# A change to a kernel

A Trainium2 kernel in raw Bass. Each change is traced through the code before it is run; then its result is given, and at the end why.

## The inputs

From the reference program:

~~~python
D_MODEL = 1024
BATCH = 1
SEQ = 2048
DEPTH = 1
N_MIXERS = 4
EPS = 1e-6
Q_BLOCK = 128
CHUNK = 64
ML_HEADS = 8
ML_DV = D_MODEL // ML_HEADS
ML_DQK = D_MODEL // (2 * ML_HEADS)
SB_HEADS = 16
SB_DH = D_MODEL // SB_HEADS
FX_HEADS = 16
FX_DH = D_MODEL // FX_HEADS
GLA_HEADS = 4
GLA_DK = D_MODEL // (2 * GLA_HEADS)
GLA_DV = D_MODEL // GLA_HEADS
GLA_RANK = 16
GLA_TAU = 16.0
D_FF = ((8 * D_MODEL + 3 * 256 - 1) // (3 * 256)) * 256
ML_IN = 2 * ML_HEADS * ML_DQK + 2 * ML_HEADS * ML_DV + 2 * ML_HEADS
SB_IN = 3 * SB_HEADS * SB_DH
FX_IN = 4 * FX_HEADS * FX_DH + FX_HEADS
GLA_IN = 2 * GLA_HEADS * GLA_DK + 2 * GLA_HEADS * GLA_DV + GLA_RANK
kernel_name = 'hybrid_mlstm_stickbreak_fox_gla_trunk'
_drawn_inputs = setup_inputs
def setup_inputs(seed: int = 0) -> dict:
    key = jax.random.key(seed)
    keys = jax.random.split(key, 26)
    f32 = jnp.float32
    def nrm(i, shape, scale):
        return jax.random.normal(keys[i], shape, f32) * scale
    n_ml = len(range(0, DEPTH, N_MIXERS))
    n_sb = len(range(1, DEPTH, N_MIXERS))
    n_fx = len(range(2, DEPTH, N_MIXERS))
    n_gla = len(range(3, DEPTH, N_MIXERS))
    d = D_MODEL
    ml_b_if = jnp.concatenate([
        jnp.broadcast_to(nrm(10, (n_ml, ML_HEADS), 0.1), (n_ml, ML_HEADS)),
        jnp.linspace(3.0, 6.0, ML_HEADS, dtype=f32)[None, :] + nrm(11, (n_ml, ML_HEADS), 0.1)], axis=-1)
    return {
        'x': nrm(0, (BATCH, SEQ, d), 1.0),
        'mix_norm_g': 1.0 + nrm(1, (DEPTH, d), 0.05),
        'ffn_norm_g': 1.0 + nrm(2, (DEPTH, d), 0.05),
        'ffn_w_gate': nrm(3, (DEPTH, d, D_FF), d ** -0.5),
        'ffn_w_up': nrm(4, (DEPTH, d, D_FF), d ** -0.5),
        'ffn_w_down': nrm(5, (DEPTH, D_FF, d), D_FF ** -0.5),
        'ml_w_in': nrm(6, (n_ml, d, ML_IN), d ** -0.5),
        'ml_b_if': ml_b_if,
        'ml_norm_g': 1.0 + nrm(7, (n_ml, ML_HEADS * ML_DV), 0.05),
        'ml_w_out': nrm(8, (n_ml, ML_HEADS * ML_DV, d), (ML_HEADS * ML_DV) ** -0.5),
        'sb_w_in': nrm(9, (n_sb, d, SB_IN), d ** -0.5),
        'sb_w_out': nrm(12, (n_sb, SB_HEADS * SB_DH, d), (SB_HEADS * SB_DH) ** -0.5),
        'fx_w_in': nrm(13, (n_fx, d, FX_IN), d ** -0.5),
        'fx_b_f': jnp.linspace(2.0, 5.0, FX_HEADS, dtype=f32)[None, :] + nrm(14, (n_fx, FX_HEADS), 0.1),
        'fx_q_norm_g': 1.0 + nrm(15, (n_fx, FX_DH), 0.05),
        'fx_k_norm_g': 1.0 + nrm(16, (n_fx, FX_DH), 0.05),
        'fx_w_out': nrm(17, (n_fx, FX_HEADS * FX_DH, d), (FX_HEADS * FX_DH) ** -0.5),
        'gla_w_in': nrm(18, (n_gla, d, GLA_IN), d ** -0.5),
        'gla_w_gate_up': nrm(19, (n_gla, GLA_RANK, GLA_HEADS * GLA_DK), GLA_RANK ** -0.5),
        'gla_b_gate': nrm(20, (n_gla, GLA_HEADS * GLA_DK), 0.1),
        'gla_norm_g': 1.0 + nrm(21, (n_gla, GLA_HEADS * GLA_DV), 0.05),
        'gla_w_out': nrm(22, (n_gla, GLA_HEADS * GLA_DV, d), (GLA_HEADS * GLA_DV) ** -0.5),
    }
def setup_inputs(seed=0):
    import zlib
    import numpy as np
    out = dict(_drawn_inputs(seed))
    spreads = {}
    factors = {}
    for name, (base, spread) in spreads.items():
        noise = np.random.default_rng([zlib.crc32(name.encode()), seed]).standard_normal(out[name].shape)
        drawn = base * np.exp(spread * noise) if base else spread * noise
        out[name] = jnp.asarray(drawn.astype(out[name].dtype))
    for name, factor in factors.items():
        out[name] = (out[name] * factor).astype(out[name].dtype)
    return out
~~~

## The kernel

This version passes the check below. Parts that the changes do not touch are left out, as marked.

~~~python
from contextlib import ExitStack
import concourse.bass as bass
from concourse import mybir
F32 = mybir.dt.float32
F32R = mybir.dt.float32r
BF16 = mybir.dt.bfloat16
ALU = mybir.AluOpType
ACT = mybir.ActivationFunctionType
AX_X = mybir.AxisListType.X
P = 128
D = 1024
SEQ = 2048
# ... lines 13 to 18 left out
HALVES = 2
TOK = SEQ // HALVES
TILES = TOK // P
NB = 512
TBS = TOK // NB
# ... lines 24 to 29 left out
GROUPS = FF // (2 * P)
# ... lines 31 to 34 left out
NE = 7 * GROUPS
# ... lines 36 to 53 left out
def down_load_of(kind, n):
    return next(i for i, (k, a, b, _) in enumerate(DOWN_LOADS) if k == kind and a <= n < b)
# ... lines 56 to 62 left out
def mlstm_layer(nc, x, mix_norm_g, ffn_norm_g, w_gate, w_up, w_down, w_in, b_if, norm_g, w_out, out):
    x_rows = x[0].rearrange("(t p) d -> t p d", p=P)
    out_rows = out[0].rearrange("(t p) d -> t p d", p=P)
# ... lines 66 to 70 left out
    with ExitStack() as ctx:
        def sem(name):
            return ctx.enter_context(nc.semaphore(name))
# ... lines 74 to 88 left out
        u_hi = place("u_hi", r_u, [P, TBS, KD, NB], F32R)
        u_lo = place("u_lo", r_u + 32 * KB, [P, TBS, KD, NB], F32R)
        r_v = region(TILES * HEADS * VW * 4)
        v1 = place("v1", r_v, [P, TILES, HEADS, VW], F32)
        res = place("res", r_v, [P, TILES, D], F32)
# ... lines 94 to 96 left out
        wo1 = [place("wo1_hi", r_q, [P, KD, NB], F32R), place("wo1_lo", r_q + 16 * KB, [P, KD, NB], F32R)]
# ... lines 98 to 102 left out
        x_in = [place(f"x_in{i}", at, [P, D], F32) for i, at in enumerate(x_at)]
        gain2 = place("gain2", r_a, [P, D], F32)
        xn2 = [place(f"xn2_{s}", r_a + 4 * KB * (s + 1), [P, D], F32) for s in range(2)]
        r_b = region(16 * KB)
        raw = [place(f"raw{s}", r_b + 8 * KB * s, [P, KD, 2 * P], F32) for s in range(2)]
        r_c = region(28 * KB + HEADS * VW * 4)
        cols = place("cols", r_c, [P, TOK], F32)
        negm = place("negm", r_c + 4 * KB, [P, TOK], F32R)
        wint = place("wint", r_c + 8 * KB, [P, TOK], F32R)
        t0 = place("t0", r_c + 12 * KB, [HEADS, TOK], F32)
        t1 = place("t1", r_c + 16 * KB, [HEADS, TOK], F32)
        t2 = place("t2", r_c + 20 * KB, [HEADS, TOK], F32)
        t3 = place("t3", r_c + 24 * KB, [HEADS, TOK], F32)
        t4 = place("t4", r_c + 28 * KB, [HEADS, TOK], F32)
        if_w = place("if_w", r_c + 12 * KB, [P, KD, P], F32R)
        raw_first = place("raw_first", r_c + 24 * KB, [P, KD, 2 * P], F32)
        v_st = place("v_st", r_c, [P, 2, NB], F32)
        dmat = place("dmat", r_c + 12 * KB, [P, HEADS, P], F32)
        hrow = place("hrow", r_c + 16 * KB, [P, HEADS, DV], F32)
        qkc = place("qkc", r_c + 20 * KB, [P, QK_BLOCKS, P], F32)
        kw = place("kw", r_c + 24 * KB, [P, HEADS, DQK], F32)
        qw = place("qw", r_c + 26 * KB, [P, 4, P], F32)
        num = place("num", r_c + 28 * KB, [P, HEADS, VW], F32)
        wo0 = [place("wo0_hi", r_c, [P, KD, NB], F32R), place("wo0_lo", r_c + 16 * KB, [P, KD, NB], F32R)]
        wo = [wo0, wo1]
        wo_raw = [place("wo0_raw", r_c + 16 * KB, [P, KD, NB], F32), place("wo1_raw", r_q + 16 * KB, [P, KD, NB], F32)]
        t23_op = place("t23_op", r_c, [P, 2, 2, 4, NB], F32R)
        t4_op = place("t4_op", r_v, [P, 4, 2, 4, P], F32R)
        raw_f = [[place(f"raw_f{f}{s}", (r_b if f == 0 else r_q + 24 * KB) + 4 * KB * s, [P, KD, P], F32)
                  for s in range(2)] for f in range(2)]
        ring_at = [r_b + 8 * KB, r_b + 12 * KB, r_a + 12 * KB, r_q, r_q + 4 * KB, r_q + 8 * KB, r_q + 12 * KB]
        ring = [place(f"ring{i}", at, [P, 2, NB], F32R) for i, at in enumerate(ring_at)]
        kept_at = [[r_v + (16 + 2 * i) * KB for i in range(7)],
                   [r_q + (16 + 2 * i) * KB for i in range(4)] + [r_a + 2 * KB * i for i in range(3)]]
        kept = [[place(f"kept{b}_{i}", at, [P, NB], F32) for i, at in enumerate(kept_at[b])] for b in range(2)]
        g_in = [place(f"g_in{i}", r_b + 2 * KB * i, [P, NB], F32) for i in range(4)]
        def blocks(name, *runs):
            ats = [at + 2 * KB * i for at, n in runs for i in range(n)]
            return [place(f"{name}_{n}", at, [P, NB], F32) for n, at in enumerate(ats)]
        down = {"B11": blocks("b11", (r_u, 4), (r_u + 32 * KB, 4), (r_u + 8 * KB, 3)),
                "B22": blocks("b22", (r_u + 14 * KB, 1), (r_u + 40 * KB, 4), (r_u + 16 * KB, 4), (r_u + 48 * KB, 2)),
                "B12": blocks("b12", (r_c, 11)),
                "B21": blocks("b21", (r_u + 52 * KB, 2), (r_u + 24 * KB, 4), (r_u + 56 * KB, 4), (r_c + 22 * KB, 1))}
        state = small("state", [P, 4, VW])
        colt = small("colt", [P, TILES, 72])
        ident = small("ident", [P, P])
        ident_b = small("ident_b", [P, P], BF16)
        pick = small("pick", [P, HEADS, P], F32R)
        mask = small("mask", [P, 4, P], BF16)
        not_first = small("not_first", [HEADS, TOK], BF16)
        if_raw = small("if_raw", [P, KD, 2 * HEADS])
        bias = small("bias", [P, 1])
        head_g = small("head_g", [P, HEADS])
        m_end = small("m_end", [HEADS, 1])
        m_prev = small("m_prev", [HEADS, TILES])
        nm_end = small("nm_end", [HEADS, TILES])
        dec = small("dec", [P, 4])
        nv = small("nv", [P, 2, 8])
        eps = small("eps", [P, 1])
        junk_at = region(2 * KB)
        junk = place("junk", junk_at, [P, D], BF16)
        t2_rows = place("t2_rows", junk_at, [P, NB], F32)
        hv = small("hv", [P, 10, HEADS])
        assert top[0] <= nc.sbuf_usable_end, (top[0], nc.sbuf_usable_end)
        pick_src = place("pick_src", r_q, [P, HEADS, P], F32)
        ps = ctx.enter_context(nc.psum_tensor("ps", [P, 8, NB], F32))
        ops_hbm = nc.dram_tensor("ops_hbm", [HALVES, 7, GROUPS, P, NB], F32, kind="Internal").ap()
        h_hbm = nc.dram_tensor("h_hbm", [SEQ // P, P, D], F32, kind="Internal").ap()
        def banks(b, n=1):
            return ps[:, b:b + n, :].rearrange("p b n -> p (b n)")
        EPS_SET, IDENT_SET, PICK_SET, CONST_SET = 1, 3, 6, 12
        x_loaded = [sem(f"x_loaded{s}") for s in range(7)]
        gain_loaded = sem("gain_loaded")
        if_loaded = sem("if_loaded")
        raw_loaded = [sem(f"raw_loaded{s}") for s in range(2)]
        wo_loaded = [sem(f"wo_loaded{s}") for s in range(2)]
        raw_f_loaded = [[sem(f"raw_f_loaded{f}{s}") for s in range(2)] for f in range(2)]
        down_loaded = [sem(f"down_loaded{i}") for i in range(len(DOWN_LOADS))]
        g_loaded = [sem(f"g_loaded{i}") for i in range(4)]
        ops_stored = [sem(f"ops_stored{b}") for b in range(2)]
        h_stored = [sem(f"h_stored{i}") for i in range(TILES)]
        res_loaded = [sem(f"res_loaded{s}") for s in range(4)]
        bias_loaded = sem("bias_loaded")
        out_stored = sem("out_stored")
        const_pool = sem("const_pool")
        const_dve = sem("const_dve")
        prep_done = sem("prep_done")
        pool_passed = sem("pool_passed")
        dve_passed = sem("dve_passed")
        sp_passed = sem("sp_passed")
        ssq_done = sem("ssq_done")
        var_done = sem("var_done")
        lnv_done = sem("lnv_done")
        rstd0_done = sem("rstd0_done")
        rstd_step = sem("rstd_step")
        xn_done = sem("xn_done")
        xt_done = sem("xt_done")
        uhi_done = sem("uhi_done")
        ulo_done = sem("ulo_done")
        split_hi = sem("split_hi")
        split_lo = sem("split_lo")
        if_hi_done = sem("if_hi_done")
        if_lo_done = sem("if_lo_done")
        if_done = sem("if_done")
        proj_done = sem("proj_done")
        qk_kept = sem("qk_kept")
        v_staged = sem("v_staged")
        vt_done = sem("vt_done")
        v_kept = sem("v_kept")
        gate_dve = sem("gate_dve")
        gate_act = sem("gate_act")
        colt_turned = sem("colt_turned")
        colt_kept = sem("colt_kept")
        qkc_ready = sem("qkc_ready")
        wint_spread = sem("wint_spread")
        darg_done = sem("darg_done")
        k_turned = sem("k_turned")
        dmat_done = sem("dmat_done")
        dec_done = sem("dec_done")
        qw_done = sem("qw_done")
        kw_done = sem("kw_done")
        s_done = sem("s_done")
        sd_done = sem("sd_done")
        upd_done = sem("upd_done")
        n_done = sem("n_done")
        num_kept = sem("num_kept")
        state_done = sem("state_done")
        sq_done = sem("sq_done")
        post_step = sem("post_step")
        hln_done = sem("hln_done")
        hrs_done = sem("hrs_done")
        h_done = sem("h_done")
        h_turned = sem("h_turned")
        ht_kept = sem("ht_kept")
        o_step = sem("o_step")
        o_gated = sem("o_gated")
        hg0_done = sem("hg0_done")
        hg1_done = sem("hg1_done")
        wohi_done = sem("wohi_done")
        wolo_done = sem("wolo_done")
        hghi_done = sem("hghi_done")
        hglo_done = sem("hglo_done")
        outp_done = sem("outp_done")
        res_added = sem("res_added")
        t_made = sem("t_made")
        turned2 = sem("turned2")
        op_hi_done = sem("op_hi_done")
        op_lo_done = sem("op_lo_done")
        w_summed = sem("w_summed")
        w_hi_done = sem("w_hi_done")
        w_lo_done = sem("w_lo_done")
        fed = sem("fed")
        kept_act = sem("kept_act")
        kept_dve = sem("kept_dve")
        t_summed = sem("t_summed")
        e_hi_done = sem("e_hi_done")
        ea_lo_done = sem("ea_lo_done")
        e_lo_done = sem("e_lo_done")
        drained = sem("drained")
        added = sem("added")
        quad_done = sem("quad_done")
        def past(count):
            return count + 1
        def start_at_one(engine, *counters):
            for counter in counters:
                engine.sem_inc(counter, 1)
        def tile_of(i):
# ... lines 270 to 322 left out
        def _(sp):
            def load_out(jj):
                for s in range(2):
                    rows = slice(4 * s, 4 * s + 4)
                    sp.dma_start(wo_raw[jj][:, rows, :], w_out_k[:, rows, NB * jj:NB * jj + NB])\
                        .then_inc(wo_loaded[s], 16)
            def load_pair(p, s):
                sp.dma_start(raw[s][:, :, :], w_in_k[:, :, bass.ds(p * 2 * P, 2 * P)]).then_inc(raw_loaded[s], 16)
            def load_feed(n, f, s):
                w = w_gate_k if s == 0 else w_up_k
                sp.dma_start(raw_f[f][s][:, :, :], w[:, :, bass.ds(n * (2 * P) + f * P, P)])\
                    .then_inc(raw_f_loaded[f][s], 16)
            for h in range(HALVES):
                def load_x(hh, i):
                    slot, _ = x_slot(hh, i)
                    sp.dma_start(x_in[slot][:, :], x_rows[hh * TILES + i]).then_inc(x_loaded[slot], 16)
                def load_gain1():
                    sp.dma_start(gain1[:, :], mix_norm_g[0:1, :].partition_broadcast(P)).then_inc(gain_loaded, 16)
                def load_first():
                    sp.dma_start(raw_first[:, :, :], w_in_k[:, :, 0:2 * P]).then_inc(raw_loaded[0], 16)
                if h == 0:
# ... lines 344 to 346 left out
                        load_x(0, i)
                    load_first()
                    for i in range(4, 7):
                        load_x(0, i)
                    sp.wait_ge(xt_done, past(1))
                    load_x(0, 7)
                sp.wait_ge(if_lo_done, past(h))
                sp.dma_start(if_raw[:, :, :], w_in_k[:, :, BLOCKS * P:BLOCKS * P + 2 * HEADS]).then_inc(if_loaded, 16)
                sp.wait_ge(drained, past(h * NE))
                load_pair(1, 1)
                with sp.Fori(1, VB // 4) as j:
                    for s in range(2):
                        sp.wait_ge(split_lo, past(h * SP_ + 4 * j + 2 * s - 2))
                        load_pair(2 * j + s, s)
                with sp.Fori(0, TILES) as c:
                    for s in range(2):
                        sp.wait_ge(split_lo, past(h * SP_ + 2 * c + (VB - 1 + s)))
                        sp.dma_start(raw[s][:, :, 0:P], w_in_k[:, :, bass.ds((QK_BLOCKS + s) * P + c * (2 * P), P)])\
                            .then_inc(raw_loaded[s], 16)
                for p in range(2):
                    sp.wait_ge(split_lo, past(h * SP_ + OB - 1 + p))
                    load_pair((BLOCKS - O_BLOCKS) // 2 + p, p)
                sp.wait_ge(h_turned, past(h * 8 + 8))
                load_out(0)
                for p in range(2, 4):
                    sp.wait_ge(split_lo, past(h * SP_ + OB + 2 * p - 2))
                    load_pair((BLOCKS - O_BLOCKS) // 2 + p, p % 2)
                sp.wait_ge(split_lo, past(h * SP_ + UNITS - 2))
                load_feed(0, 0, 0)
                load_feed(0, 0, 1)
                sp.wait_ge(proj_done, past(h * PJ + PJ))
                sp.dma_start(gain2[:, :], ffn_norm_g[0:1, :].partition_broadcast(P)).then_inc(gain_loaded, 16)
                sp.wait_ge(hglo_done, h * 8 + 8)
                load_out(1)
                sp.wait_ge(outp_done, past(h * 16 + 16))
                load_feed(0, 1, 0)
                load_feed(0, 1, 1)
                with sp.Fori(1, GROUPS) as n:
                    for f in range(2):
                        for s in range(2):
                            sp.wait_ge(w_lo_done, h * NF + n * 14 + (11 + 2 * f + s - 14))
                            load_feed(n, f, s)
                def load_down(i):
                    kind, a, b, _ = DOWN_LOADS[i]
                    cols_ = slice(NB, 2 * NB) if kind[2] == "2" else slice(0, NB)
                    for n in range(a, b):
                        sp.dma_start(down[kind][n][:, :], w_down_k[2 * n + (kind[1] == "2"), :, cols_])\
                            .then_inc(down_loaded[i], 16)
                def load_g(e):
                    if e >= 4:
                        sp.wait_ge(ea_lo_done, past(h * NE + e - 3))
                    sp.dma_start(g_in[e % 4][:, :], ops_hbm[h, STORED.index(DRAIN[e // GROUPS]), e % GROUPS])\
                        .then_inc(g_loaded[e % 4], 16)
                for i, (_, _, _, after) in enumerate(DOWN_LOADS):
                    if i in LOAD_AT:
                        continue
                    sp.wait_ge(fed, h * NF + (NF - 14 + after))
                    load_down(i)
                    if i == 1:
                        sp.wait_ge(w_lo_done, h * NF + (NF - 2))
                        sp.wait_ge(ops_stored[0], h * 672 + 560)
                        sp.wait_ge(ops_stored[1], h * 560 + 448)
                        for e in range(4):
                            load_g(e)
                for e in range(4, NE):
                    if e == GROUPS - 2:
                        sp.wait_ge(ops_stored[1], h * 560 + 560)
                    if e == GROUPS - 1:
                        sp.wait_ge(ops_stored[0], h * 672 + 672)
                    load_g(e)
                    for i, at in LOAD_AT.items():
                        if at == e:
                            sp.wait_ge(fed, h * NF + NF)
                            load_down(i)
                    if h + 1 < HALVES and 30 <= e < 37:
                        load_x(h + 1, e - 30)
                        if e == 30:
                            load_gain1()
                    if h + 1 < HALVES and e == 60:
                        load_first()
# ... lines 427 to 432 stand in the diff
            nc.gpsimd.memset(ident[:, :], 0.0).then_inc(const_pool, 1)
            pool.wait_ge(const_pool, 2)
            nc.gpsimd.affine_select(out=ident[:, :], in_=ident[:, :], compare_op=ALU.not_equal, fill=1.0, base=0,
                                    pattern=[[-1, P]], channel_multiplier=1).then_inc(const_pool, 1)
            nc.gpsimd.memset(pick_src[:, :, :], 0.0).then_inc(const_pool, 1)
            for row in (0, 32):
                pool.wait_ge(const_pool, 4 + (1 if row else 0))
                nc.gpsimd.affine_select(out=pick_src[:, :, :], in_=pick_src[:, :, :], compare_op=ALU.not_equal,
                                        fill=1.0, base=-row, pattern=[[-1, HEADS], [0, P]], channel_multiplier=1)\
                    .then_inc(const_pool, 1)
            nc.gpsimd.memset(mask[:, :, :], 0.0).then_inc(const_pool, 1)
            nc.gpsimd.memset(not_first[:, :], 1.0).then_inc(const_pool, 1)
            nc.gpsimd.memset(m_end[:, :], 0.0).then_inc(const_pool, 1)
            nc.gpsimd.memset(state[:, :, :], 0.0).then_inc(const_pool, 1)
            pool.wait_ge(const_pool, 10)
            nc.gpsimd.affine_select(out=mask[:, :, :], in_=mask[:, :, :], compare_op=ALU.is_ge, fill=MASKED, base=0,
                                    pattern=[[0, 4], [1, P]], channel_multiplier=-1).then_inc(const_pool, 1)
            nc.gpsimd.memset(not_first[:, :].rearrange("p (c t) -> p c t", t=P)[:, :, 0:1], 0.0)\
                .then_inc(const_pool, 1)
            def clear_rows():
                nc.gpsimd.memset(if_w[:, :, :].bitcast(F32), 0.0).then_inc(prep_done, 1)
                nc.gpsimd.memset(cols[:, :], 0.0).then_inc(prep_done, 1)
                for tile in (negm, wint):
                    nc.gpsimd.memset(tile[:, :].bitcast(F32), 0.0).then_inc(prep_done, 1)
            def set_ones():
                nc.gpsimd.memset(v1[:, :, :, DV:VW], 1.0).then_inc(prep_done, 1)
            clear_rows()
            set_ones()
            for row, first in ((0, 0), (32, HEADS)):
                pool.dma_start(bias[row:row + HEADS, :], b_if[0, first:first + HEADS].rearrange("(p a) -> p a", a=1))\
                    .then_inc(bias_loaded, 16)
            pool.dma_start(head_g[:, :], norm_g[0].rearrange("(h p) -> p h", p=P),
                           allow_slow_non_contiguous=True).then_inc(bias_loaded, 16)
            for h in range(HALVES):
                def squares(c):
                    pool.wait_ge(num_kept, h * 16 + c * 2 + 2)
                    pool.wait_ge(h_turned, past(h * 8 + c))
                    nc.gpsimd.tensor_tensor(hrow[:, :, :], num[:, :, 0:DV], num[:, :, 0:DV], ALU.mult)\
                        .then_inc(sq_done, 1)
                with pool.Fori(0, TILES) as c:
                    squares(c)
                pool.wait_ge(hg1_done, past(h * 8 + 8))
                pool.sem_inc(pool_passed, 1)
                for q in range(4):
                    pool.dma_start(res[:, 2 * q:2 * q + 2, :],
                                   x_rows[bass.ds(h * TILES + 2 * q, 2)].rearrange("t p d -> p t d"))\
                        .then_inc(res_loaded[q], 16)
                for i in range(TILES):
                    pool.wait_ge(res_added, h * 16 + 8 + i + 1)
                    pool.sem_inc(pool_passed, 1)
                    pool.dma_start(h_hbm[h * TILES + i], res[:, i, :]).then_inc(h_stored[i], 16)
                def store_group(n, b, is_second=False):
                    base = h * (14 * GROUPS) + n * 14
                    for kind, kept_in, after in (("P1", 1, 3), ("P4", 5, 6), ("P5", 2, 10), ("P6", 0, 11), ("P7", 4, 12),
                                                 ("P2", 6, 13), ("P3", 3, 14)):
                        pool.wait_ge(kept_dve, base + after)
                        pool.sem_inc(pool_passed, 1)
                        pool.dma_start(ops_hbm[h, STORED.index(kind), bass.ds(n, 1)].rearrange("a p n -> (a p) n"),
                                       kept[b][kept_in][:, :]).then_inc(ops_stored[b], 16)
# ... lines 492 to 499 stand in the diff
                def store_out(first, half, after, rows=2):
                    cols_ = slice(half * NB, half * NB + NB)
                    for a, i in enumerate(range(first, first + 4, rows)):
                        pool.wait_ge(added, past(h * 16 + after + a + 1))
                        pool.sem_inc(pool_passed, 1)
                        pool.dma_start(out_rows[bass.ds(h * TILES + i, rows), :, cols_].rearrange("t p d -> p t d"),
                                       res[:, i:i + rows, cols_]).then_inc(out_stored, 16)
                store_out(0, 1, 6)
                store_out(4, 1, 8)
                store_out(0, 0, 10)
                if h + 1 < HALVES:
# ... lines 511 to 522 stand in the diff
                s = nv[:, i[1], :]
                nc.scalar.activation(junk, src, ACT.Square, accum_out=s[:, 0:1]).then_inc(ssq_done, 1)
                act.wait_ge(ssq_done, i[0] + 1)
                nc.scalar.activation(s[:, 2:3], s[:, 0:1], ACT.Ln, scale=1.0 / D, bias=eps[:, 0:1])\
                    .then_inc(lnv_done, 1)
                act.wait_ge(lnv_done, i[0] + 1)
                nc.scalar.activation(s[:, 3:4], s[:, 2:3], ACT.Exp, scale=-0.5).then_inc(rstd0_done, 1)
            def norm_hi(i, cols_, bank):
                act.wait_ge(xt_done, past(i + 1))
                t, now = cols_
                nc.scalar.copy(u_hi[:, t, :, now], banks(bank, 2).rearrange("p (k t) -> p k t", k=KD))\
                    .then_inc(uhi_done, 1)
            def split_block(h, b):
                act.wait_ge(proj_done, past(h * PJ + groups_until(max(0, b - 1))))
                s, at, n = raw_of(b)
                act.wait_ge(raw_loaded[s], h * (16 * RAW) + 16 * (n + 1))
                src = raw_first if b < 2 else raw[s]
                nc.scalar.copy(wp_hi[b % 2][:, :, :], src[:, :, at:at + P]).then_inc(split_hi, 1)
            def norm1_sum(h, i):
                slot, count = x_slot(h, i)
                act.wait_ge(x_loaded[slot], count)
                if i >= 2:
                    act.wait_ge(xn_done, h * XT + i - 1)
                norm_sum((h * XT + i, i % 2), x_in[slot][:, :], junk[:, :])
            def norm1_hi(h, i):
                norm_hi(h * TILES + i, tile_of(i), (0 if h else 4) + 2 * (i % 2))
            def split_beside(h, c, s):
                act.wait_ge(proj_done, past(h * PJ + c * 2 + (groups_until(VB) + 1 - s)))
                act.wait_ge(raw_loaded[s], h * (16 * RAW) + c * 16 + 16 * (RAW_VB + 2 - s))
                nc.scalar.copy(wp_hi[s][:, :, :], raw[s][:, :, 0:P]).then_inc(split_hi, 1)
            def split_out(h, jj, s):
                act.wait_ge(wo_loaded[s], h * 32 + 16 * (jj + 1))
                rows = slice(4 * s, 4 * s + 4)
                nc.scalar.copy(wo[jj][0][:, rows, :], wo_raw[jj][:, rows, :]).then_inc(wohi_done, 1)
            start_at_one(act, qk_kept, v_staged, ht_kept, o_gated)
            act.wait_ge(const_pool, EPS_SET)
            for h in range(HALVES):
                if h == 0:
                    nc.scalar.preload_act_table_set("natural_log_exp_and_others")
                    for i in range(TILES):
                        norm1_sum(0, i)
                        if i == 4:
                            split_block(0, 0)
                        if i == 6:
                            split_block(0, 1)
                        if i >= 1:
                            norm1_hi(0, i - 1)
                    norm1_hi(0, TILES - 1)
                else:
                    act.wait_ge(drained, past(h * NE))
                    split_block(h, 1)
                act.wait_ge(if_loaded, h * 16 + 16)
                act.wait_ge(prep_done, h * 5 + 1)
                nc.scalar.copy(if_w[:, :, :].rearrange("p k (a c) -> p k a c", c=32)[:, :, 0:2, 0:HEADS],
                               if_raw[:, :, :].rearrange("p k (a c) -> p k a c", a=2)).then_inc(if_hi_done, 1)
                def gate_part(b):
                    if b == 1:
                        act.wait_ge(gate_dve, h * 13 + 3)
                        nc.scalar.activation(t2[:, :], t2[:, :], ACT.Exp).then_inc(gate_act, 1)
                        act.wait_ge(gate_act, h * 7 + 1)
                        nc.scalar.activation(t2[:, :], t2[:, :], ACT.Ln, bias=1.0).then_inc(gate_act, 1)
                    if b == 3:
                        act.wait_ge(gate_dve, h * 13 + 8)
                        nc.scalar.activation(cols[64:64 + HEADS, :], t3[:, :], ACT.Exp, scale=-1.0)\
                            .then_inc(gate_act, 1)
                        nc.scalar.copy(negm[0:HEADS, :], t4[:, :]).then_inc(gate_act, 1)
                        act.wait_ge(gate_dve, h * 13 + 11)
                        nc.scalar.activation(t2[:, :], t2[:, :], ACT.Exp).then_inc(gate_act, 1)
                        nc.scalar.activation(cols[32:32 + HEADS, :], t0[:, :], ACT.Exp).then_inc(gate_act, 1)
                        act.wait_ge(gate_act, h * 7 + 5)
                        nc.scalar.copy(wint[0:HEADS, :], t2[:, :]).then_inc(gate_act, 1)
                def keep_qk(b, t, n):
                    act.wait_ge(proj_done, past(h * PJ + n + 1))
                    nc.scalar.mul(qk[:, b, t * NB:t * NB + NB], banks(2 * (b % 2) + t),
                                  1.0 if b < 4 else float(DQK) ** -0.5).then_inc(qk_kept, 1)
                act.wait_ge(const_dve, 1)
                keep_qk(0, 0, 0)
                keep_qk(1, 0, 1)
                keep_qk(0, 1, 2)
                split_block(h, 2)
# ... lines 603 to 654 left out
                def sigmoid_kept(j, bank):
                    sigmoid(j, bank, qk[:, bass.ds(j, 1), 0:NB].rearrange("p a n -> p (a n)"))
# ... lines 657 to 730 left out
                for i in range(TILES):
# ... lines 732 to 736 left out
                    norm_sum((h * XT + TILES + i, i % 2), res[:, i, :], xn2[i % 2][:, :])
# ... lines 738 to 750 left out
                def drain_hi(e):
                    n, kind = e % GROUPS, DRAIN[e // GROUPS]
                    act.wait_ge(g_loaded[e % 4], h * (16 * len(range(e % 4, NE, 4))) + 16 * (e // 4) + 16)
                    if e < 3:
                        act.wait_ge(fed, h * NF + (NF - 14 + 7 + e + 1))
                    else:
                        act.wait_ge(drained, past(h * NE + e - 2))
# ... lines 758 to 814 left out
                if h + 1 < HALVES:
                    nc.scalar.preload_act_table_set("natural_log_exp_and_others")
                for e in range(3, NE):
                    drain_hi(e)
                    if h + 1 < HALVES:
# ... lines 820 to 826 left out
        def _(dve):
# ... lines 828 to 855 left out
            def norm1_rows(h, i):
                if i == 0:
                    dve.wait_ge(gain_loaded, h * 32 + 16)
                    dve.sem_inc(dve_passed, 1)
# ... lines 860 to 872 left out
            start_at_one(dve, split_lo, if_lo_done, h_done, ulo_done, v_kept, state_done, sd_done, hg1_done,
                         ea_lo_done, e_lo_done, added)
# ... lines 875 to 877 left out
            for h in range(HALVES):
# ... lines 879 to 1055 left out
                def gate_heads(i, t, sig):
                    return nc.vector.scalar_tensor_tensor(
                        out=hg[:, i, t * NB:t * NB + NB].rearrange("p (c n) -> p c n", n=P),
# ... lines 1059 to 1066 left out
                def gate_first(head):
                    dve.wait_ge(o_gated, past(h * 16 + head + 1))
                    gate_heads(head, 0, qk[:, head, 0:NB]).then_inc(hg0_done, 1)
# ... lines 1070 to 1087 left out
                def add_out(a, i, jj):
# ... lines 1089 to 1091 left out
                    nc.vector.tensor_tensor(res[:, i, jj * NB:jj * NB + NB], banks(out_bank(a, jj)),
                                            res[:, i, jj * NB:jj * NB + NB], ALU.add).then_inc(res_added, 1)
# ... lines 1094 to 1134 left out
                def norm2_rows(i):
                    if i < 4:
                        dve.wait_ge(h_stored[i], h * 16 + 16)
                    dst = res[:, i, :] if i < 4 else xn2[i % 2][:, :]
                    norm_rows((h * XT + TILES + i, i % 2), res[:, i, :], gain2[:, :], dst)
                def make_t(i):
                    p = i - 4
                    made = h * 16 + 4 * p
                    first, second = res[:, p, 0:NB], res[:, p, NB:D]
                    now_first, now_second = xn2[i % 2][:, 0:NB], xn2[i % 2][:, NB:D]
# ... lines 1145 to 1218 left out
                def drain_lo(e):
                    drain_sum(e + 2)
                    dve.wait_ge(e_hi_done, h * (2 * NE) + 2 * e + 1)
                    nc.vector.tensor_tensor(ring[e % 3][:, 1, :], g_in[e % 4][:, :], ring[e % 3][:, 0, :].bitcast(F32),
                                            ALU.subtract).then_inc(ea_lo_done, 1)
                    dve.wait_ge(e_hi_done, h * (2 * NE) + 2 * e + 2)
# ... lines 1225 to 1229 left out
                def add_product(i):
# ... lines 1231 to 1233 left out
                    for j in range(4) if i == 6 else (0, 2):
                        if i == 6 and j < 3:
                            dve.wait_ge(quad_done, h * 3 + j + 1)
                        else:
                            dve.wait_ge(drained, past(h * NE + i * GROUPS + GROUPS))
# ... lines 1239 to 1241 left out
                        rows = res[:, first + j:first + j + n, half * NB:half * NB + NB]
                        nc.vector.tensor_tensor(rows, ps[:, bank + j:bank + j + n, :], rows, ALU.add).then_inc(added, 1)
# ... lines 1244 to 1294 left out
                for e in range(3, NE):
# ... lines 1296 to 1298 left out
                    if h + 1 < HALVES:
# ... lines 1300 to 1307 left out
        def _(pe):
            def three_passes(out_, steps):
                n = len(steps)
                for k, (wh, wl, mh, ml) in enumerate(steps):
# ... lines 1312 to 1329 left out
            start_at_one(pe, outp_done, h_turned, proj_done, xt_done, vt_done, drained)
            pe.wait_ge(const_pool, IDENT_SET)
            for h in range(HALVES):
# ... lines 1333 to 1350 left out
                else:
# ... lines 1352 to 1357 left out
                    pe.wait_ge(added, past(h * 16))
# ... lines 1359 to 1537 left out
                def turn_unit(n):
# ... lines 1539 to 1541 left out
                    if n < 4:
                        pe.wait_ge(xn_done, h * XT + TILES + n + 1)
                        turn_rows(res[:, n, :], bank, turned2)
# ... lines 1545 to 1548 left out
                    if part == 0:
                        turn_four(res[:, p, 0:NB], bank)
                        last = turn_four(rows[:, NB:D], bank + 1)
                    elif part == 1:
                        turn_four(t2_rows[:, :], bank)
                        last = turn_four(rows[:, 0:NB], bank + 1)
                    else:
                        last = turn_four(res[:, p, NB:D], bank)
# ... lines 1557 to 1621 left out
                def drain(e):
# ... lines 1623 to 1626 left out
                    pe.wait_ge(e_lo_done, past(h * NE + e + 1))
                    if n == 0 and i >= 2:
                        pe.wait_ge(added, past(h * 16 + 2 * i - 2))
                    fresh = kind in ("P1", "P5", "P2")
                    for j in range(4):
# ... lines 1632 to 1638 left out
                        if e == NE - 1 and j < 3:
                            last.then_inc(quad_done, 1)
                    last.then_inc(drained, 1)
                pe.wait_ge(kept_dve, h * (14 * GROUPS) + 14 * (GROUPS - 1))
                for e in range(NE):
                    if e == GROUPS:
                        pe.wait_ge(kept_dve, h * (14 * GROUPS) + 14 * GROUPS)
                    if h + 1 < HALVES and e >= TURN_AT:
                        if e == TURN_AT:
                            pe.wait_ge(added, past(h * 16 + 12))
# ... lines 1649 to 1653 left out
def kernel(**inputs):
# ... lines 1655 to 1664 left out
    for i, (shape, dtype) in enumerate(_OUTS):
# ... lines 1666 to 1671 left out
~~~

## The check

Each version is built for the chip and then run in the instruction-level simulator with its race detector on. The run must end, and the outputs must be finite and agree with the reference within bounds. A version can fail by a data race, a semaphore race, a deadlock, NaN or inf, wrong values, a read of memory that it has not written, or a refusal by the build. The simulator fills memory that was never written with NaN and refuses most reads of bytes that still belong to an earlier tile.

## Change 1, to the kernel above

~~~diff
--- before.py
+++ after.py
@@ -427,6 +427,10 @@
                     if h + 1 < HALVES and e == 72:
                         sp.wait_ge(xt_done, past((h + 1) * TILES + 1))
                         load_x(h + 1, 7)
+            for a, i in enumerate(range(4, TILES)):
+                sp.wait_ge(added, past((HALVES - 1) * 16 + 12 + a + 1))
+                sp.dma_start(out_rows[(HALVES - 1) * TILES + i, :, 0:NB], res[:, i, 0:NB]).then_inc(out_stored, 16)
+            sp.wait_ge(out_stored, HALVES * 160)
         @block.gpsimd
         def _(pool):
             nc.gpsimd.memset(eps[:, :], EPS).then_inc(const_pool, 1)
@@ -492,8 +496,9 @@
                 groups_in_turn(pool, store_group)
                 pool.wait_ge(ops_stored[0], h * 672 + 672)
                 pool.wait_ge(fed, h * NF + NF)
-                pool.sem_inc(pool_passed, 1)
                 for q in range(4):
+                    pool.wait_ge(drained, past(h * NE + 3 * q))
+                    pool.sem_inc(pool_passed, 1)
                     pool.dma_start(res[:, 2 * q:2 * q + 2, :],
                                    h_hbm[bass.ds(h * TILES + 2 * q, 2)].rearrange("t p d -> p t d"))\
                         .then_inc(res_loaded[q], 16)
@@ -511,12 +516,11 @@
                     pool.wait_ge(e_lo_done, past(h * NE + NE))
                     pool.sem_inc(pool_passed, 1)
                     clear_rows()
-                store_out(4, 0, 12, 1)
-                pool.wait_ge(out_stored, h * 160 + 160)
-                pool.sem_inc(pool_passed, 1)
                 if h + 1 < HALVES:
+                    store_out(4, 0, 12, 1)
+                    pool.wait_ge(out_stored, h * 160 + 160)
+                    pool.sem_inc(pool_passed, 1)
                     set_ones()
-            pool.wait_ge(out_stored, HALVES * 160)
         @block.scalar
         def _(act):
             def norm_sum(i, src, junk):
~~~

### Trace

1. Hunks in order.
- Hunk 1: after its half loop, SP gains four DMAs from `res[:, i, 0:NB]`, i = 4..7, to `out_rows[8 + i]`. Each sits behind `added` and adds 16 to `out_stored`. A closing `sp.wait_ge(out_stored, HALVES * 160)` follows.
- Hunk 2: the four Pool reloads of `res` from `h_hbm` each get `pool.wait_ge(drained, past(h * NE + 3 * q))`. `pool_passed` rises four times there instead of once.
- Hunk 3: `store_out(4, 0, 12, 1)`, its `out_stored` wait and its pass increment run only when h + 1 < HALVES. Pool's closing wait on 320 goes.

2. Indices of the SP stores. HALVES = 2 and TILES = SEQ/HALVES/P = 8, so a = 0..3 gives i = 4..7 and DRAM rows 12, 13, 14, 15. The old call in half 1, `store_out(4, 0, 12, 1)`, iterated `range(4, 8, 1)` with half = 0, columns 0:512 and rows h*8 + i = 12..15. Both cover the same bytes once. Source and destination are both [128, 512] fp32. Plain SBUF to HBM with no cast is legal from SP, which the Trainium skill's DMA page calls the HWDGE path. All 128 partitions are used, so descriptors stay far below 65,535 per engine. The names `out_rows`, `res` and `added` are defined in the enclosing function.

3. Are the bytes finished when SP reads them? SP waits for `past(16 + 12 + a + 1)` = 30, 31, 32, 33. The old Pool waits were `past(h * 16 + after + a + 1)` = the same numbers at h = 1. `added` starts at 1 through `start_at_one(dve, ...)`.
Per half, `add_product(i)` gives 2 increments for i = 0..5 and, by `for j in range(4) if i == 6`, 4 for i = 6: 12 + 4 = 16. Value 30 is 1 + 16 + 13, the first of the four adds of i = 6 in half 1. Each increment is attached to the `tensor_tensor(rows, ..., ALU.add)` that writes the rows, so it marks completion. The lines that set `first`, `half` and `n` are left out, but the old store paired the same counts with the same rows. This closes on the attached `.then_inc(added, 1)`.

4. Can SP reach the new stores? It must finish half 1's loads first. The last is `load_g(76)`: NE = 7 * GROUPS, and the constant `h * 672 + 672` = 6 groups * 7 * 16 for one parity with 560 for the other gives GROUPS = 11 and NE = 77. That load waits on `ea_lo_done` = 77 + 76 - 3, produced by `drain_lo` on DVE. Neither that nor the `fed` waits needs an output store. In half 1 the `h + 1 < HALVES` loads are skipped. SP's waits for 30..33 therefore sit after everything it must supply. No cycle here.

5. Count of `out_stored`. Half 0: `store_out(0,1,6)`, `(4,1,8)` and `(0,0,10)` issue two DMAs each, and `(4,0,12,1)` issues four: 10 * 16 = 160. Pool waits for `0 * 160 + 160`. Half 1: Pool issues six, giving 96, and SP four, giving 64, for a total of 320. `HALVES * 160` = 320 is met only when all twenty are complete, whichever queue ends first. The DMA page warns that two DMAs in flight on one semaphore can satisfy a partial count. This wait takes the full sum, so no partial count is trusted.

6. Could SP's increments satisfy Pool's 160 wait in half 0? SP's first store needs `added` at 30, which is half 1's thirteenth add. Those adds work on `res` as reloaded in half 1, and the reload is issued by Pool after `groups_in_turn(pool, store_group)` of h = 1. That lies after the 160 wait in Pool's order. `added` past 17 also cannot arise before half 1's adds. Pool's wait therefore precedes every SP increment of `out_stored`. The printed link is `pool.wait_ge(out_stored, h * 160 + 160)` before `set_ones()` and the next iteration; the DVE wait on `res_loaded` is left out. A second link also holds: the first half-1 DMA from Pool puts x into `res`, and Pool later waits for `res_added` at 16 + 8 + i + 1, so half 1's DVE work interleaves with Pool after that point.

7. Two queues now increment `out_stored`. Is a zero start broken? The skill says a DMA semaphore must be 0 at first DMA use and dedicated. Its first DMA use is Pool's in half 0 at 0, and it serves only output stores. SP's later increments are additive. The skill states no rule against increments from SP and Pool to one semaphore; this remains a small uncertainty about the builder. No wait sits between the two sets, and the only wait ahead is the full total.

8. Reload waits. For h = 0 the thresholds are `past(0)`, `past(3)`, `past(6)`, `past(9)` = 1, 4, 7, 10. For h = 1 they are 78, 81, 84, 87. `drained` is raised only by PE, once at start and once per `drain(e)`. Threshold 10 is met after e = 8. Does PE need `res` before that? `if n == 0 and i >= 2` first waits on `added` at e = 22. Drains 0..8 need `kept_dve`, `e_lo_done` and down loads, none fed by these reloads.

9. Could DVE block ahead of `e_lo_done` for e <= 8 on a reload? The earliest `add_product(0)` waits for `drained` past h*NE + 11, so DVE must already have made `e_lo_done` for e = 0..10 ahead of it in program order. Even a `res_loaded[3]` wait next to it would face, in half 0, a Pool threshold of 10, already passed. No cycle, first or second half.

10. Old contents of the region. `res` spans 32 KiB from r_v, over `kept[0]` (r_v + 16..30 KiB) and `t4_op` (first 16 KiB). The reload still stands behind `ops_stored[0]` at h*672 + 672 and `fed` at h*NF + NF. The extra waits only move the writes later, so both protections hold. The source `h_hbm` is stored in this half before, and per tile `h_stored[i]` reaches its count: DVE waits for it for i < 4. The unchanged Pool waits cover the remainder no less than before, since the read is not earlier. Readers of `res` keep their separate `res_loaded[q]`, still 16 per DMA.

11. `pool_passed` now rises by three more per half. No printed line waits on it; it is incremented after waits only. If a left-out line waited on it the counts would matter, but nothing printed does.

12. Later Pool work. In half 0 `clear_rows()` and the output stores follow the reloads, all behind counts reached after e = 10. `set_ones()` writes v1, which overlays `res`. In half 0 it still follows all ten stores through the 160 wait. In half 1 no `set_ones` runs, so dropping Pool's wait exposes no bytes. The kernel's end is held by SP's wait on 320, which includes Pool's six.

13. Weighing: the riskiest new access is SP's read of `res[:, 4:8, 0:NB]`, closed by `sp.wait_ge(added, past((HALVES - 1) * 16 + 12 + a + 1))`. The next is the shared `out_stored`, closed by the full total of 320. The reload waits close on the drain order. The forecast is that the version passes, with residual doubt over increments of one semaphore from two queues.

Verdict before the run: it passes the check (chance of passing: 87 in 100).

### Result

The version failed with a semaphore race.

~~~text
SemaphoreRace: SP (I-872) increments semaphore 147:out_stored from 256 to 272 and is not ordered after Pool (I-16546)'s wait for it >= 256, which can be met by Pool (I-1505) (incremented it to 176), Pool (I-1508) (incremented it to 192), Pool (I-1511) (incremented it to 208), Pool (I-1514) (incremented it to 224), Pool (I-1517) (incremented it to 240), Pool (I-1520) (incremented it to 256) and also by Pool (I-1508) (incremented it to 192), Pool (I-1511) (incremented it to 208), Pool (I-1514) (incremented it to 224), Pool (I-1517) (incremented it to 240), Pool (I-1520) (incremented it to 256) and this update: on hardware the wait may pass after either.
~~~

## Trying a fix

SP's first store in the last half takes `out_stored` from 256 to 272, unordered after a Pool wait for 256. Pool alone adds 160 in half 0 and six times 16 in half 1, 176 to 256, exactly that threshold. With SP's increment, five of Pool's six suffice, so one Pool store may be unfinished. No printed line waits for 256; the wait likely comes from the build, which covers Pool's own DMAs at the end of its program. Hunk 1 set this off by putting SP's `.then_inc(out_stored, 16)` on Pool's semaphore. All four SP stores share the slip. SP needs its own completion semaphore. Ordering SP after that final wait would need another signal, while a separate count removes the mixture. SP's closing wait becomes 64 on its own and 256 on `out_stored`.

~~~diff
--- before.py
+++ after.py
@@ -185,4 +185,5 @@
         bias_loaded = sem("bias_loaded")
         out_stored = sem("out_stored")
+        out_last_stored = sem("out_last_stored")
         const_pool = sem("const_pool")
         const_dve = sem("const_dve")
@@ -430,6 +431,7 @@
             for a, i in enumerate(range(4, TILES)):
                 sp.wait_ge(added, past((HALVES - 1) * 16 + 12 + a + 1))
-                sp.dma_start(out_rows[(HALVES - 1) * TILES + i, :, 0:NB], res[:, i, 0:NB]).then_inc(out_stored, 16)
-            sp.wait_ge(out_stored, HALVES * 160)
+                sp.dma_start(out_rows[(HALVES - 1) * TILES + i, :, 0:NB], res[:, i, 0:NB]).then_inc(out_last_stored, 16)
+            sp.wait_ge(out_last_stored, 64)
+            sp.wait_ge(out_stored, HALVES * 160 - 64)
         @block.gpsimd
         def _(pool):
~~~

`out_stored` now receives only Pool's sixteen increments, so 160 and 256 each need every Pool DMA counted, and `out_last_stored` reaches 64 only through SP's four stores. The new risks are one more semaphore, with `out_stored` at number 147 and 77 names after it, so 256 should suffice, and a left-out use of `pool_passed` or a second hidden race around the reload waits. The printed waits suggest neither, so passing is likely. Chance of passing: 90 in 100.

The patched version passed the check.

The run confirms that separate counters end the semaphore race. It does not show where Pool's wait for 256 stands: that the build adds it is a guess, and the patched version was not run on a chip. The patch cures the fault and keeps the four stores on SP. The reload waits ran only together with the rest, so they are not proven alone. No other printed DMA counter is shared by two queues.

## Why change 1 failed

The rule behind the message is this: an increment that a `>=` wait did not count, and that could stand in for one that it counted, must be ordered after that wait, or after the increments that the wait counted. SP's `added` thresholds give neither order. Before the change Pool issued all twenty stores and waited for their full total. On a chip Pool's wait could pass with a store in flight; SP's wait for 320 still covered every store, and whether the early pass harms anything is not settled here.

The trace in hindsight. Step 7 went wrong. It saw that two queues increment `out_stored`, then closed with "No wait sits between the two sets, and the only wait ahead is the full total." It assumed that the printed waits were the only ones, though it had just recalled the skill's rule to dedicate a DMA semaphore. Step 5 relied on the same thing: its total of 320 is right, but it protects only the 320 wait. Step 13 repeated the slip by calling the shared `out_stored` "closed by the full total of 320".

The printed code showed the risk. SP's first store is held by `past((HALVES - 1) * 16 + 12 + a + 1)` = 30 and by no completion of Pool's last six stores, so every multiple of 16 from 176 to 304 could be reached by more than one set of increments. The diff also removed Pool's `pool.wait_ge(out_stored, HALVES * 160)`, leaving those six with no printed wait on Pool. Step 12 noted the removal and asked only about bytes and about SP's wait on 320.

Step 10 was loose too: it closed the `h_hbm` read on "The unchanged Pool waits", naming a completion wait only for tiles i < 4. Two counts were wrong without touching the verdict. Step 11's three more passes per half holds for half 0 only: in half 1 the dropped `store_out(4, 0, 12, 1)` and the dropped closing pass take five away, so `pool_passed` rises by two fewer than before. Step 4 left out `past`: the last `load_g` waits for 77 + 76 - 3 + 1 = 151.

To carry over. When stores move to another queue, give them their own completion semaphore, so that every value any engine may wait for can be met by one set of increments only. Where the old queue loses its closing wait, treat its own total as such a value, since a wait at that total may exist that the kernel does not print.
